# A change to a kernel

A Trainium2 kernel in Tile. Each change is traced through the code before it is run; then its result is given, and at the end why.

## The inputs

From the reference program:

~~~python
D_MODEL = 1024
BATCH = 1
SEQ = 1024
DEPTH = 1
HEAD_DIM = 64
MIX_WIDTH = D_MODEL
SB_WIDTH = MIX_WIDTH // 2
SB_HEADS = SB_WIDTH // HEAD_DIM
DF_V_DIM = 2 * HEAD_DIM
DF_WIDTH = MIX_WIDTH - SB_WIDTH
DF_HEADS = DF_WIDTH // DF_V_DIM
DF_QK_WIDTH = DF_HEADS * 2 * HEAD_DIM
IN_PROJ_WIDTH = 3 * SB_WIDTH + 2 * DF_QK_WIDTH + DF_WIDTH
SCALE = HEAD_DIM ** -0.5
Q_BLOCK = 128
ALIBI_SLOPES = tuple(2.0 ** (-8.0 * (h + 1) / DF_HEADS) for h in range(DF_HEADS))
N_GROUPS = 4
EXPERTS_PER_GROUP = 4
N_EXPERTS = N_GROUPS * EXPERTS_PER_GROUP
TOP_K_IN_GROUP = 2
D_EXPERT = D_MODEL // 2
PLE_DIM = 256
NORM_EPS = 1e-6
kernel_name = 'hymba_stickbreak_diffattn_hmoe_ple'
_drawn_inputs = setup_inputs
def setup_inputs(seed: int = 0) -> dict:
    key = jax.random.key(seed)
    ks = jax.random.split(key, 23)
    f32 = jnp.float32
    def nrm(k, shape, scale):
        return jax.random.normal(k, shape, f32) * scale
    def gain(k, shape):
        return 1.0 + 0.02 * jax.random.normal(k, shape, f32)
    return {
        'x': nrm(ks[0], (BATCH, SEQ, D_MODEL), 1.0),
        'p': nrm(ks[1], (DEPTH, BATCH, SEQ, PLE_DIM), 1.0),
        'g_mix': gain(ks[2], (DEPTH, D_MODEL)),
        'w_in': nrm(ks[3], (DEPTH, D_MODEL, IN_PROJ_WIDTH), D_MODEL ** -0.5),
        'lambda_q1': nrm(ks[4], (DEPTH, HEAD_DIM), 0.1),
        'lambda_k1': nrm(ks[5], (DEPTH, HEAD_DIM), 0.1),
        'lambda_q2': nrm(ks[6], (DEPTH, HEAD_DIM), 0.1),
        'lambda_k2': nrm(ks[7], (DEPTH, HEAD_DIM), 0.1),
        'g_sb_out': gain(ks[8], (DEPTH, SB_WIDTH)),
        'g_df_out': gain(ks[9], (DEPTH, DF_V_DIM)),
        'w_out': nrm(ks[10], (DEPTH, MIX_WIDTH, D_MODEL), MIX_WIDTH ** -0.5),
        'g_ffn': gain(ks[11], (DEPTH, D_MODEL)),
        'w_router_group': nrm(ks[12], (DEPTH, D_MODEL, N_GROUPS), D_MODEL ** -0.5),
        'b_router_group': nrm(ks[13], (DEPTH, N_GROUPS), 0.01),
        'w_router_expert': nrm(ks[14], (DEPTH, D_MODEL, N_EXPERTS), D_MODEL ** -0.5),
        'b_router_expert': nrm(ks[15], (DEPTH, N_EXPERTS), 0.01),
        'w_expert_gate': nrm(ks[16], (DEPTH, N_EXPERTS, D_MODEL, D_EXPERT), D_MODEL ** -0.5),
        'w_expert_up': nrm(ks[17], (DEPTH, N_EXPERTS, D_MODEL, D_EXPERT), D_MODEL ** -0.5),
        'w_expert_down': nrm(ks[18], (DEPTH, N_EXPERTS, D_EXPERT, D_MODEL), D_EXPERT ** -0.5),
        'g_ple': gain(ks[19], (DEPTH, D_MODEL)),
        'w_ple_gate': nrm(ks[20], (DEPTH, D_MODEL, D_MODEL), D_MODEL ** -0.5),
        'w_ple_proj': nrm(ks[21], (DEPTH, PLE_DIM, D_MODEL), PLE_DIM ** -0.5),
        'g_final': gain(ks[22], (D_MODEL,)),
    }
def setup_inputs(seed=0):
    import zlib
    import numpy as np
    out = dict(_drawn_inputs(seed))
    spreads = {}
    factors = {'lambda_q2': 3.162,
     'g_sb_out': 3.092,
     'g_df_out': 3.678,
     'g_ffn': 2.993,
     'b_router_group': 5.89,
     'b_router_expert': 8.0,
     'g_ple': 8.0,
     'g_final': 2.828}
    for name, (base, spread) in spreads.items():
        noise = np.random.default_rng([zlib.crc32(name.encode()), seed]).standard_normal(out[name].shape)
        drawn = base * np.exp(spread * noise) if base else spread * noise
        out[name] = __import__('jax').numpy.asarray(drawn.astype(out[name].dtype))
    for name, factor in factors.items():
        out[name] = (out[name] * factor).astype(out[name].dtype)
    return out
~~~

## The kernel

This version passes the check below. Parts that the changes do not touch are left out, as marked.

~~~python
import math
from contextlib import ExitStack
import concourse.bass as bass
import concourse.tile as tile
from concourse import mybir
FT = mybir.dt.float32
FR = mybir.dt.float32r
BF = mybir.dt.bfloat16
I32 = mybir.dt.int32
AF = mybir.ActivationFunctionType
OP = mybir.AluOpType
AX = mybir.AxisListType.X
PSUM = bass.MemoryType.PSUM
DRAM = bass.MemoryType.DRAM
D = 1024
S = 1024
NB = S // 128
NC = D // 128
EPS = 1e-6
NEG = -1e30
NE = 16
FE = 512
CAP = 192
TROWS = 1152 * NE
def bcast(ap, n):
    return bass.AP(tensor=ap.tensor, offset=ap.offset, ap=[[0, 128], [1, n]])
class Ctx:
    pass
def scatter(k, out, idx, src, before):
    i = k.nc.gpsimd.indirect_dma_start(out=out, out_offset=bass.IndirectOffsetOnAxis(ap=idx, axis=0),
                                       in_=src, in_offset=None)
    for o in before:
        k.tc.declare_no_dep(i.ins, o.ins, reason="other rows")
    before.append(i)
def split(nc, hi, lo, src):
    nc.scalar.activation(hi, src, AF.Copy)
    nc.vector.tensor_tensor(lo, src, hi.bitcast(FT), OP.subtract)
def rstd_of(nc, pool, ss, n, shape, tag):
    v = pool.tile(shape, FT, name="rs_v", tag=tag + "v")
    i = pool.tile(shape, I32, name="rs_i", tag=tag + "i")
    y = pool.tile(shape, FT, name="rs_y", tag=tag + "y")
    t = pool.tile(shape, FT, name="rs_t", tag=tag + "t")
# ... lines 43 to 54 left out
def rmsnorm_rows(nc, pool, out, x, g, junk, tag):
    ss = pool.tile([128, 1], FT, name="ss", tag=tag + "ss")
    nc.scalar.activation(junk, x, AF.Square, accum_out=ss)
    r = rstd_of(nc, pool, ss, D, [128, 1], tag)
    nc.vector.scalar_tensor_tensor(out, x, r, g, op0=OP.mult, op1=OP.mult)
def consts(k, ctx):
    nc, tc = k.nc, k.tc
    pool = ctx.enter_context(tc.tile_pool(name="consts", bufs=1))
    k.cp = pool
    ji = pool.tile([128, 128], I32, name="ji")
    nc.gpsimd.iota(ji, pattern=[[1, 128]], base=0, channel_multiplier=-1)
    k.ident = pool.tile([128, 128], FT, name="ident")
    nc.vector.tensor_scalar(k.ident, ji, 0.0, None, op0=OP.is_equal)
    k.identb = pool.tile([128, 128], BF, name="identb")
    nc.vector.tensor_copy(k.identb, k.ident)
    k.maskb = pool.tile([128, 128], BF, name="maskb")
    nc.vector.tensor_scalar(k.maskb, ji, 0.0, NEG, op0=OP.is_ge, op1=OP.mult)
    k.ones = pool.tile([128, 1], FT, name="ones")
    nc.vector.memset(k.ones, 1.0)
    lq = pool.tile([1, 4, 64], FT, name="lq")
    for i, a in enumerate((k.lambda_q1, k.lambda_k1, k.lambda_q2, k.lambda_k2)):
        nc.sync.dma_start(lq[:, i, :], a)
    lp = pool.tile([1, 2, 64], FT, name="lp")
    ls = pool.tile([1, 2], FT, name="ls")
# ... lines 79 to 82 left out
    lam = pool.tile([1, 1], FT, name="lam1")
    nc.vector.scalar_tensor_tensor(lam, ls[:, 1:2], -k.lam0, ls[:, 0:1], op0=OP.add, op1=OP.subtract)
    k.neglam = pool.tile([128, 1], FT, name="neglam")
    nc.gpsimd.partition_broadcast(k.neglam, lam, channels=128)
def norm_block(k, pa, pp, g, b):
    nc = k.nc
    xt = pa.tile([128, D], FT, name="xt", bufs=3)
# ... lines 90 to 92 left out
    ht = pa.tile([128, D], FT, name="ht", bufs=2)
    rmsnorm_rows(nc, pa, ht, xt, g, ht, "a")
    half, q0 = b // 4, (b % 4) * 128
    for c in range(0, NC, 4):
        ps = pp.tile([128, 4, 128], FT, name="tpa")
# ... lines 98 to 100 left out
def load_w(k, col, eng=None):
    nc = k.nc
    raw = k.wp.tile([128, NC, 128], FT, name="wraw", bufs=2)
    nc.sync.dma_start(raw, k.w_in[0, :, col:col + 128].rearrange("(c p) n -> p c n", p=128))
    hi = k.wp.tile([128, NC, 128], FR, name="whi", bufs=2)
    lo = k.wp.tile([128, NC, 128], FR, name="wlo", bufs=2)
    nc.scalar.activation(hi, raw, AF.Copy)
    (eng or nc.vector).tensor_tensor(lo, raw, hi.bitcast(FT), OP.subtract)
    return hi, lo
def group_items(k, W, spans, evac):
    nc = k.nc
    items = []
    for s0, s1 in spans:
# ... lines 114 to 116 left out
        def mm(c0, s0=s0, s1=s1, half=half, o=o, n=n, st=st):
            if c0 == 0:
                st["ps"] = k.pmm.tile([128, 512], FT, name="mm", bufs=2)
# ... lines 120 to 131 left out
HALVES = ((0, 512), (512, 1024))
QUARTERS = ((0, 256), (256, 512), (512, 768), (768, 1024))
ROWS2 = ((0, 64), (64, 128))
def evac_k(k, P):
    nc = k.nc
    def f(s0, s1, ps):
        s = slice(s0, s1)
        for i, (a, b) in enumerate(ROWS2):
            oa, ob = ROWS2[1 - i]
            nc.scalar.activation(P.K[i][a:b, s], ps[a:b], AF.Copy)
            nc.vector.tensor_tensor(P.K[i][oa:ob, s], ps[a:b], P.K[i][a:b, s].bitcast(FT), OP.subtract)
    return f
def evac_q(k, P, scale):
    nc = k.nc
    def f(s0, s1, ps):
        s = slice(s0, s1)
        for i, (a, b) in enumerate(ROWS2):
            oa, ob = ROWS2[1 - i]
            nc.scalar.activation(P.Qh[i][a:b, s], ps[a:b], AF.Copy, scale=scale)
            nc.vector.scalar_tensor_tensor(P.Ql[i][a:b, s], ps[a:b], scale, P.Qh[i][a:b, s].bitcast(FT),
                                           op0=OP.mult, op1=OP.subtract)
            nc.gpsimd.dma_start(P.Qh[i][oa:ob, s], P.Qh[i][a:b, s])
            nc.gpsimd.dma_start(P.Ql[i][oa:ob, s], P.Ql[i][a:b, s])
    return f
def evac_v(k, P):
    nc = k.nc
    def f(s0, s1, ps):
        n = (s1 - s0) // 128
        b0 = s0 // 128
        vt = k.wk.tile([128, 512], FT, name="vt", bufs=1)
        nc.scalar.activation(vt[:, :n * 128], ps, AF.Copy)
        pt = k.pmm.tile([128, 4, 128], FT, name="mm", bufs=2)
        def turn():
            for j in range(n):
                nc.tensor.transpose(pt[:, j, :], vt[:, j * 128:(j + 1) * 128], k.ident)
            with k.tc.high_priority(offset=k.boost):
                if P.df:
                    split(nc, P.V[:, 0, b0:b0 + n, :], P.V[:, 1, b0:b0 + n, :], pt[:, :n])
                else:
                    p4 = pt.rearrange("p j (h d) -> p j h d", h=2)
                    for h in range(2):
                        split(nc, P.V[:, h, b0:b0 + n, 0:64], P.V[:, h, b0:b0 + n, 64:128], p4[:, :n, h, :])
        P.turns.append(turn)
    return f
def pair(k, p):
    P = Ctx()
# ... lines 178 to 190 left out
def alloc_pair(k, P, pool):
    P.K = [pool.tile([128, S], FR, name=f"K{i}") for i in range(2)]
    P.Qh = [pool.tile([128, S], FR, name=f"Qh{i}") for i in range(2)]
    P.Ql = [pool.tile([128, S], FR, name=f"Ql{i}") for i in range(2)]
    P.V = pool.tile([128, 2, NB, 128], FR, name="V")
def weights_item(k, P, i, eng=None):
    def f():
        P.W[i] = load_w(k, P.cols[i], eng)
    return (0.0, f)
def value_projection(k, P):
    g = group_items(k, lambda: P.W[2], HALVES, evac_v(k, P))
    turn = (0.45, lambda: P.turns.pop(0)())
    return g[:4] + [turn], g[4:] + [turn]
def key_query_projection(k, P):
    items = group_items(k, lambda: P.W[0], HALVES, evac_k(k, P))
    items.append(weights_item(k, P, 2))
    return items + group_items(k, lambda: P.W[1], HALVES, evac_q(k, P, P.qscale))
def chunks_of(n):
    if n <= 512:
        return [(0, n)]
    w = (n // 128 + 1) // 2 * 128
    return [(0, n - w), (n - w, n)]
def scores(k, P, c, i, c0, c1, mask):
    nc = k.nc
    z = k.pz.tile([128, 512], FT, name="z", bufs=3)
    w = c1 - c0
    wm = max(w, 256)
    q = slice(i * 128, (i + 1) * 128)
    nc.tensor.matmul(z[:, :wm], P.Qh[c][:, q], P.K[c][:, c0:c0 + wm], start=True, stop=False)
    nc.tensor.matmul(z[:, :wm], P.Ql[c][:, q], P.K[c][:, c0:c0 + wm], start=False, stop=not mask)
    if mask:
        nc.tensor.matmul(z[:, w - 128:w], k.identb, k.maskb, start=False, stop=True)
    return z[:, :w]
def turn_rows(k, pr, rows, g, W):
    nc = k.nc
    ps = k.ptp.tile([128, 2, 2, 128], FT, name="tp", bufs=2)
    hi = k.wt.tile([128, 2, 2, 128], FR, name="wth")
    lo = k.wt.tile([128, 2, 2, 128], FR, name="wtl")
# ... lines 229 to 233 left out
    with k.tc.high_priority(offset=k.boost):
# ... lines 235 to 242 left out
def sb_row_items(k, P, h, i, out):
# ... lines 244 to 248 left out
    for c0, c1 in reversed(ch):
        def f(c0=c0, c1=c1):
            if c1 == n:
                st["b"] = k.rows.tile([128, S], FT, name="row")
                st["k"] = k.rows.tile([128, S], FT, name="keep", bufs=2)
            beta, keep = st["b"], st["k"]
            z = scores(k, P, h, i, c0, c1, c1 == n)
            nc.scalar.activation(keep[:, c0:c1], z, AF.Sigmoid, scale=-1.0)
            nc.scalar.activation(beta[:, c0:c1], z, AF.Sigmoid)
            if c0 == 0:
                a = keep[:, :n][:, ::-1]
                nc.vector.tensor_tensor_scan(a, a, k.zeros.to_broadcast([128, n]), 1.0, op0=OP.mult, op1=OP.add)
                nc.vector.tensor_tensor(beta[:, :n - 1], beta[:, :n - 1], keep[:, 1:n], OP.mult)
                out.append(beta)
        items.append(((c1 - c0) / 512 * 0.43, f))
    return items
def df_row_items(k, P, i, out):
# ... lines 266 to 271 left out
    for c in range(2):
        st = {}
        for x, (c0, c1) in enumerate(ch):
            def f(c=c, x=x, c0=c0, c1=c1, st=st):
                if x == 0:
                    st["row"] = (k.rows.tile([128, S], FT, name="keep", bufs=2) if c
                                 else k.rows.tile([128, S], FT, name="row"))
                    st["m"] = k.wk.tile([128, 4], FT, name="dfm", bufs=6)
                row, m = st["row"], st["m"]
                z = scores(k, P, c, i, c0, c1, False)
                nc.vector.tensor_tensor_reduce(row[:, c0:c1], z, k.dist[:, off + c0:off + c1], scale=1.0,
                                               scalar=-3e38, op0=OP.add, op1=OP.max, accum_out=m[:, x:x + 1])
                if x < len(ch) - 1:
                    return
                if len(ch) == 2:
                    nc.vector.tensor_tensor(m[:, 0:1], m[:, 0:1], m[:, 1:2], OP.max)
                nc.vector.tensor_scalar(m[:, 2:3], m[:, 0:1], -P.slope, None, op0=OP.mult)
                nc.scalar.activation(row[:, :n], row[:, :n], AF.Exp, scale=P.slope, bias=m[:, 2:3],
                                     accum_out=m[:, 3:4])
                r = k.wk.tile([128, 1], FT, name="dfr", bufs=6)
                nc.vector.reciprocal(r, m[:, 3:4])
                if c == 1:
                    nc.vector.tensor_tensor(r, r, k.neglam, OP.mult)
                es.append(row)
                rs.append(r)
                if c == 0:
                    nc.scalar.activation(row[:, :n], row[:, :n], AF.Copy, scale=r)
                else:
                    nc.vector.scalar_tensor_tensor(es[0][:, :n], row[:, :n], r, es[0][:, :n],
                                                   op0=OP.mult, op1=OP.add)
                    out.append(es[0])
            items.append(((c1 - c0) / 512 * 0.43, f))
    return items
def attend_items(k, P):
# ... lines 306 to 317 left out
    OT = {}
    def value_items(pr, h, rows):
        W = {}
        st = {}
        nj = 2 * pr + 2
        def turn(g):
            turn_rows(k, pr, rows, g, W)
        def value(g):
            if g == 0:
                st["po"] = k.ppv.tile([128, 256], FT, name="pv", bufs=1)
# ... lines 328 to 340 left out
            if h == 0:
                OT[pr] = k.wk.tile([128, 256], FT, name="ot", bufs=3)
            ot = OT[pr]
            with k.tc.high_priority(offset=k.boost):
                if P.df:
                    nc.scalar.activation(ot, po, AF.Copy)
                else:
                    (a, b), (oa, ob) = ROWS2[h], ROWS2[1 - h]
                    t = k.wk.tile([128, 256], FT, name="ofold", bufs=2)
# ... lines 350 to 352 left out
        T = [(0.43, lambda g=g: turn(g)) for g in range(pr + 1)]
        V = [(np * 0.107, lambda g=g: value(g)) for g in range(pr + 1)]
# ... lines 355 to 390 left out
def finish_o(k, ot, P, pr):
# ... lines 392 to 394 left out
    if P.df or P.ch:
        sq = k.wk.tile([128, 256], FT, name="sq", bufs=2)
# ... lines 397 to 405 left out
    ps = k.pz.tile([128, 512], FT, name="z", bufs=3)
    nc.tensor.matmul(ps[0:1, :256], k.ones, sq, start=True, stop=True)
    rw = k.wk.tile([1, 256], FT, name="rw", bufs=2)
    nc.scalar.activation(rw, ps[0:1, :256], AF.Copy)
    nc.sync.dma_start(k.ss_d[max(P.ch - 3, 0):max(P.ch - 3, 0) + 1, q], rw)
def distances(k):
    nc = k.nc
    k.dist = k.ac.tile([128, S], FT, name="sums")
    nc.gpsimd.iota(k.dist, pattern=[[1, S]], base=-(S - 128), channel_multiplier=-1,
                   allow_small_or_imprecise_dtypes=True)
    big = k.rows.tile([128, S], FT, name="row")
    nc.vector.tensor_scalar(big, k.dist, 0.0, NEG, op0=OP.is_gt, op1=OP.mult)
    nc.vector.tensor_tensor(k.dist, k.dist, big, OP.add)
def phase_attention(k):
# ... lines 420 to 423 left out
    hp = k.right.enter_context(tc.tile_pool(name="hT", bufs=1, side="right"))
    k.hT = [[hp.tile([128, NC, 512], FR, name=f"hT{h}{x}") for x in range(2)] for h in range(2)]
    k.wp = k.right.enter_context(tc.tile_pool(name="wp", bufs=2, side="right"))
    k.pmm = k.right.enter_context(tc.tile_pool(name="pmm", bufs=2, space=PSUM, side="right"))
    Ps = [pair(k, p) for p in range(8)]
    with tc.tile_pool(name="pa", bufs=2) as pa, tc.tile_pool(name="pap", bufs=4, space=PSUM) as pp:
        g = pa.tile([128, D], FT, name="gmix", bufs=1)
# ... lines 431 to 435 left out
    pool = lambda name, bufs, **kw: st.enter_context(
        tc.tile_pool(name=name, bufs=bufs, reuse_waits="tile", **kw))
# ... lines 438 to 443 left out
    qk.append(qk0.enter_context(tc.tile_pool(name="qk0", bufs=1, reuse_waits="tile")))
# ... lines 445 to 447 left out
    k.zeros = c1.tile([128, 1], FT, name="zeros")
    nc.gpsimd.memset(k.zeros, 0.0)
    k.sums = c1.tile([128, S], FT, name="sums")
    P = Ps[0]
# ... lines 452 to 459 left out
    for p in range(8):
        P = Ps[p]
# ... lines 462 to 486 left out
class OutPhase:
    def __init__(self, k):
# ... lines 489 to 491 left out
        pool = lambda name, bufs, **kw: self.st.enter_context(
            tc.tile_pool(name=name, bufs=bufs, reuse_waits="tile", side="right", **kw))
# ... lines 494 to 496 left out
        k.py = pool("py", 2, space=PSUM)
        self.gn = gn = wk.tile([128, NC], FT, name="gn", bufs=1)
# ... lines 499 to 502 left out
        self.gf = wk.tile([128, D], FT, name="gffn", bufs=1)
# ... lines 504 to 508 left out
    def bank(self, tag):
        k = self.k
        shape = [128, 512]
        if k.shared:
            return (k.pz.tile(shape, FT, name="z", bufs=3) if tag == "sm"
                    else k.ptp.tile(shape, FT, name="tp", bufs=2))
        return self.pb.tile(shape, FT, name="d" + tag, bufs=2)
    def own_banks(self):
        self.pb = self.st.enter_context(self.k.tc.tile_pool(name="db", bufs=2, space=PSUM, reuse_waits="tile"))
    def weights(self):
        k, nc = self.k, self.k.nc
        self.whi, self.wlo = [], []
        for c in range(NC):
            raw = self.wk.tile([128, D], FT, name="woraw", bufs=1)
            nc.sync.dma_start(raw, k.w_out[0, c * 128:(c + 1) * 128, :])
            self.whi.append(self.wo.tile([128, D], FR, name=f"woh{c}"))
            self.wlo.append(self.wo.tile([128, D], FR, name=f"wol{c}"))
            nc.scalar.activation(self.whi[c], raw, AF.Copy)
            nc.gpsimd.tensor_tensor(self.wlo[c], raw, self.whi[c].bitcast(FT), OP.subtract)
    def scales(self, qt):
        k, nc, wk = self.k, self.k.nc, self.wk
        ms = wk.tile([128, 2, 5], FT, name="ssn")
        with nc.allow_non_contiguous_dma(reason="rows to columns"):
            for bb in range(2):
                b = 2 * qt + bb
                nc.sync.dma_start(ms[:, bb, :], k.ss_d[:, b * 128:(b + 1) * 128].rearrange("c p -> p c"))
        nc.vector.tensor_scalar(ms[:, :, 0], ms[:, :, 0], 0.25, None, op0=OP.mult)
        self.rs[qt] = rstd_of(nc, wk, ms, 128, [128, 2, 5], "o")
    def normed(self, b):
# ... lines 538 to 541 left out
        raw = wk.tile([128, NC, 128], FT, name="oraw", bufs=2)
# ... lines 543 to 554 left out
        oh = wk.tile([128, NC, 128], FR, name="onh")
        ol = wk.tile([128, NC, 128], FR, name="onl")
        split(nc, oh, ol, raw)
        self.O[b] = oh, ol
    def proj_items(self, b):
        k, nc = self.k, self.k.nc
        st = {}
        def mm(hf, c0):
            oh, ol = self.O[b]
            f = slice(hf * 512, (hf + 1) * 512)
            if hf == 0 and c0 == 0:
                self.X1[b] = xt = self.wk.tile([128, D], FT, name="xt2", bufs=2)
                nc.sync.dma_start(xt, k.x[0, b * 128:(b + 1) * 128, :])
            if c0 == 0:
                st["ps"] = k.py.tile([128, 512], FT, name="y")
# ... lines 570 to 579 left out
    def items(self, b):
        pre = []
        if b == 0:
            pre.append((0.5, lambda: self.normed(0)))
        p = self.proj_items(b)
        if b + 1 < NB:
            p.insert(1, (0.5, lambda: self.normed(b + 1)))
        if b:
            p.insert(5, (2.7, lambda: self.tail(b - 1)))
        return pre + p
    def tail(self, b):
        k, nc, wk = self.k, self.k.nc, self.wk
        h2 = wk.tile([128, D], FT, name="h2", bufs=1)
        rmsnorm_rows(nc, wk, h2, self.X1[b], self.gf, h2, "d")
        nc.sync.dma_start(k.h2_d[b * 128:(b + 1) * 128, :], h2)
        hT = wk.tile([128, NC, 128], FT, name="h2T", bufs=1)
        for c in range(0, NC, 4):
            tp = self.bank("t")
            for j in range(4):
                nc.tensor.transpose(tp[:, j * 128:(j + 1) * 128], h2[:, (c + j) * 128:(c + j + 1) * 128], k.ident)
            nc.scalar.activation(hT[:, c:c + 4, :], tp.rearrange("p (c q) -> p c q", c=4), AF.Copy)
        lg = self.bank("sm")
        for c in range(NC):
            nc.tensor.matmul(lg[0:20, 0:128], k.wr[:, c, :], hT[:, c, :], start=(c == 0), stop=(c == NC - 1))
        lt = wk.tile([20, 128], FT, name="lt", bufs=1)
        nc.vector.tensor_copy(lt, lg[0:20, 0:128])
        lp = self.bank("sm")
        nc.tensor.transpose(lp[:, 0:20], lt, k.ident[0:20, 0:20])
        route(k, b, lp)
def route_consts(k):
    nc = k.nc
    p = k.cp
    k.wr = k.rt.tile([128, NC, 20], FT, name="wr", bufs=1)
    with nc.allow_non_contiguous_dma(reason="router weights"):
        nc.sync.dma_start(k.wr[:, :, 0:4], k.w_router_group[0].rearrange("(c p) n -> p c n", p=128))
        nc.sync.dma_start(k.wr[:, :, 4:20], k.w_router_expert[0].rearrange("(c p) n -> p c n", p=128))
    k.br = k.rt.tile([128, 20], FT, name="br", bufs=1)
    nc.sync.dma_start(k.br[:, 0:4], bcast(k.b_router_group, 4))
    nc.sync.dma_start(k.br[:, 4:20], bcast(k.b_router_expert, 16))
    io = k.rt.tile([128, 16], FT, name="io", bufs=1)
    nc.gpsimd.iota(io, pattern=[[1, 16]], base=0, channel_multiplier=0, allow_small_or_imprecise_dtypes=True)
    k.io = io
    k.wt16 = k.rt.tile([128, 16], FT, name="wt16", bufs=1)
    nc.vector.tensor_scalar(k.wt16, io, -1.0, 16.0, op0=OP.mult, op1=OP.add)
    k.acum = k.rt.tile([128, 16], BF, name="acum", bufs=1)
    nc.vector.memset(k.acum, 0.0)
    k.tri = k.rt.tile([128, 128], BF, name="tri", bufs=1)
    k.onesb = k.rt.tile([128, 128], BF, name="onesb", bufs=1)
    ji = k.rt.tile([128, 128], I32, name="ji2", bufs=1)
# ... lines 629 to 631 left out
    k.tok = k.rt.tile([128, 2, NB], I32, name="tok", bufs=1)
    nc.gpsimd.iota(k.tok, pattern=[[S, 2], [128, NB]], base=0, channel_multiplier=1)
def pick(k, sc, m, n, wts):
    nc, rt = k.nc, k.rt
    v = rt.tile([128, n], FT, name="pk_v", bufs=3)
    vm = rt.tile([128, 1], FT, name="pk_m", bufs=6)
    oh = rt.tile([128, n], FT, name="pk_o", bufs=6)
    nc.vector.scalar_tensor_tensor(v, sc, m, wts, op0=OP.is_equal, op1=OP.mult)
    nc.vector.reduce_max(vm, v, axis=AX)
    nc.vector.tensor_scalar(oh, v, vm, None, op0=OP.is_equal)
    return oh, vm
def route(k, b, lp):
    nc, rt = k.nc, k.rt
    col = lambda nm: rt.tile([128, 1], FT, name=nm, bufs=2)
    L = rt.tile([128, 20], FT, name="L")
    nc.vector.tensor_tensor(L, lp[:, 0:20], k.br, OP.add)
    G, E = L[:, 0:4], L[:, 4:20]
# ... lines 649 to 651 left out
    eg = rt.tile([128, 4], FT, name="eg")
# ... lines 653 to 656 left out
    pen = rt.tile([128, 4], FT, name="pen")
    nc.vector.tensor_scalar(pen, og, 1.0, 1e30, op0=OP.subtract, op1=OP.mult)
    Lm = rt.tile([128, 16], FT, name="Lm")
    nc.vector.tensor_tensor(Lm.rearrange("p (g e) -> p g e", g=4), E.rearrange("p (g e) -> p g e", g=4),
# ... lines 661 to 664 left out
    L2 = rt.tile([128, 16], FT, name="L2")
# ... lines 666 to 668 left out
    d, e21, den = col("dd"), col("e21"), col("den")
    nc.vector.tensor_tensor(d, m2, m1, OP.subtract)
    nc.scalar.activation(e21, d, AF.Exp)
    nc.vector.tensor_scalar(den, e21, 1.0, None, op0=OP.add)
# ... lines 673 to 675 left out
    A = rt.tile([128, 16], BF, name="A")
# ... lines 677 to 681 left out
    for i, (o, v) in enumerate(((o1, v1), (o2, v2))):
        j16 = rt.tile([128, 16], FT, name="j16")
        r = col("rk")
        nc.vector.scalar_tensor_tensor(j16, rk[:, 0:16], 16.0, o, op0=OP.mult, op1=OP.mult, accum_out=r)
        sl = rt.tile([128, 1], I32, name="slot", bufs=4)
        nc.vector.scalar_tensor_tensor(sl, r, 16.0, v, op0=OP.add, op1=OP.subtract)
        scatter(k, k.table, sl[:, 0:1], k.tok[:, i, b:b + 1], k.table_writes)
def route_tail(k):
    nc, rt, cp = k.nc, k.rt, k.cp
    k.put = cp.tile([128, NE], I32, name="put")
    nc.sync.dma_start(k.put, k.table[0:128 * NE, :].rearrange("(r e) o -> r (e o)", e=NE))
    k.puto = cp.tile([CAP - 128, NE], I32, name="puto")
    nc.sync.dma_start(k.puto, k.table[128 * NE:CAP * NE, :].rearrange("(r e) o -> r (e o)", e=NE))
    k.idxo = cp.tile([128, NE // 2], I32, name="idxo")
    k.idx = cp.tile([128, NE], I32, name="idx")
    ov = k.table[128 * NE:CAP * NE, :].rearrange("(r e t) o -> r e (t o)", e=NE // 2, t=2)
    with nc.allow_non_contiguous_dma(reason="token ids"):
        for t in range(2):
            nc.sync.dma_start(k.idxo[64 * t:64 * t + 64, :], ov[:, :, t])
    nc.vector.tensor_scalar(k.idx, k.put, S - 1, None, op0=OP.bitwise_and)
    nc.vector.tensor_scalar(k.idxo, k.idxo, S - 1, None, op0=OP.bitwise_and)
    cnt = k.bank("sm")
    nc.tensor.matmul(cnt[:, 0:16], k.onesb, k.acum, start=True, stop=True)
    n = rt.tile([128, 16], FT, name="cn_n", bufs=1)
    nc.vector.tensor_copy(n, cnt[:, 0:16])
    thr = rt.tile([128, 7], FT, name="cn_t", bufs=1)
    nc.gpsimd.iota(thr, pattern=[[128, 7]], base=CAP, channel_multiplier=0, allow_small_or_imprecise_dtypes=True)
    cmp = rt.tile([128, 16, 7], FT, name="cn_c", bufs=1)
    nc.vector.tensor_tensor(cmp, n[:, :, None].to_broadcast([128, 16, 7]),
                            thr[:, None, :].to_broadcast([128, 16, 7]), OP.is_gt)
    c = rt.tile([128, 16], FT, name="cn_x", bufs=1)
    nc.vector.reduce_sum(c, cmp, axis=AX)
    ce = rt.tile([128, 16], FT, name="cn_e", bufs=1)
    z = rt.tile([128, 1], FT, name="cn_z", bufs=1)
    nc.vector.memset(z, 0.0)
    nc.vector.tensor_tensor_scan(ce, c, z.to_broadcast([128, 16]), 0.0, op0=OP.add, op1=OP.add)
    M = rt.tile([128, 16, 16], FT, name="cn_m", bufs=1)
    nc.vector.tensor_tensor(M, ce[:, None, :].to_broadcast([128, 16, 16]),
                            k.io[:, :, None].to_broadcast([128, 16, 16]), OP.is_le)
    k.ek = cp.tile([128, 16], FT, name="ek")
    nc.vector.reduce_sum(k.ek, M, axis=AX)
    nc.vector.tensor_tensor(M, M, c[:, None, :].to_broadcast([128, 16, 16]), OP.mult)
    cs = rt.tile([128, 16], FT, name="cn_s", bufs=1)
    nc.vector.reduce_sum(cs, M, axis=AX)
    pid = rt.tile([128, 1], FT, name="cn_p", bufs=1)
    nc.gpsimd.iota(pid, pattern=[[1, 1]], base=CAP, channel_multiplier=1, allow_small_or_imprecise_dtypes=True)
    sk = rt.tile([128, 16], FT, name="cn_k", bufs=1)
    nc.vector.tensor_tensor(sk, k.io, cs, OP.subtract)
    nc.vector.tensor_scalar(sk, sk, 128.0, pid, op0=OP.mult, op1=OP.add)
    k.sk = cp.tile([128, 16], I32, name="sk")
    nc.vector.scalar_tensor_tensor(k.sk, sk, 16.0, k.ek, op0=OP.mult, op1=OP.add)
    k.nk = cp.tile([1, 1], I32, name="nk")
    nc.vector.tensor_copy(k.nk, ce[0:1, 15:16])
def phase_ple(k):
    nc = k.nc
    pl = k.ppp
    wh, wl = pl.tile([128, 2, D], FR, name="plh"), pl.tile([128, 2, D], FR, name="pll")
    for c in range(2):
        raw = pl.tile([128, D], FT, name="plraw", bufs=2)
        nc.sync.dma_start(raw, k.w_ple_proj[0, c * 128:(c + 1) * 128, :])
        split(nc, wh[:, c], wl[:, c], raw)
    for b in range(NB):
        pt = pl.tile([128, 256], FT, name="pin", bufs=2)
        nc.sync.dma_start(pt, k.p[0, 0, b * 128:(b + 1) * 128, :])
        tp = k.bank("t").rearrange("p (c q) -> p c q", c=4)
        for j in range(2):
            nc.tensor.transpose(tp[:, j, :], pt[:, j * 128:(j + 1) * 128], k.ident)
        ph, pw = (pl.tile([128, 2, 128], FR, name=n, bufs=2) for n in ("pTh", "pTl"))
        split(nc, ph, pw, tp[:, 0:2])
        o = pl.tile([128, D], FT, name="ppo", bufs=2)
        for hf in range(2):
            f = slice(hf * 512, (hf + 1) * 512)
            ps = k.py.tile([128, 512], FT, name="y")
            for c in range(2):
                nc.tensor.matmul(ps, ph[:, c], wh[:, c, f], start=(c == 0), stop=False)
                nc.tensor.matmul(ps, ph[:, c], wl[:, c, f], start=False, stop=False)
                nc.tensor.matmul(ps, pw[:, c], wh[:, c, f], start=False, stop=(c == 1))
            nc.scalar.activation(o[:, f], ps, AF.Copy)
        nc.sync.dma_start(k.pp_d[b * 128:(b + 1) * 128, :], o)
class Moe:
    def __init__(self, k):
        self.k, self.st = k, ExitStack()
        self.wp = self.pool("mw", 2, side="right")
        self.xp = self.pool("mx", 2, side="right")
        self.pt = self.pool("mtp", 2, space=PSUM, side="right")
        self.XT, self.W, self.Wd = {}, {}, {}
    def pool(self, name, bufs, **kw):
        return self.st.enter_context(self.k.tc.tile_pool(name=name, bufs=bufs, reuse_waits="tile", **kw))
    def banks(self):
        self.pgu = self.pool("mgu", 2, space=PSUM)
        self.py = self.pool("mpy", 1, space=PSUM)
    def fetch(self, idx):
        k = self.k
        xr = self.xp.tile([128, D], FT, name="xr", bufs=3)
        k.nc.gpsimd.indirect_dma_start(out=xr, out_offset=None, in_=k.h2_d,
                                       in_offset=bass.IndirectOffsetOnAxis(ap=idx, axis=0))
        return xr
    def tokens(self, xr, places):
        k, nc = self.k, self.k.nc
        for c in range(0, NC, 4):
            tp = self.pt.tile([128, 4, 128], FT, name="mt")
            for j in range(4):
                nc.tensor.transpose(tp[:, j, :], xr[:, (c + j) * 128:(c + j + 1) * 128], k.ident)
            for e, lo, n, p0 in places:
                hi, bl = self.XT[e]
                s = (slice(None), slice(c, c + 4), slice(lo, lo + n))
                src = tp[:, :, p0:p0 + n]
                with k.tc.high_priority(offset=150):
                    nc.scalar.activation(hi[s], src, AF.Copy)
                    nc.vector.tensor_tensor(bl[s], src, hi[s].bitcast(FT), OP.subtract)
    def new_x(self, e):
        self.XT[e] = (self.xp.tile([128, NC, CAP], FR, name="xh", bufs=2),
                      self.xp.tile([128, NC, CAP], BF, name="xbl", bufs=2))
    def prepare(self, e):
        k = self.k
        if e % 2 == 0:
            self.new_x(e)
            self.new_x(e + 1)
            self.tokens(self.fetch(k.idxo[:, e // 2:e // 2 + 1]), [(e, 128, 64, 0), (e + 1, 128, 64, 64)])
        self.tokens(self.fetch(k.idx[:, e:e + 1]), [(e, 0, 128, 0)])
    def weights(self, i):
        k, nc, wp = self.k, self.k.nc, self.wp
        e, f = divmod(i, 4)
        W = []
        for w, nm in ((k.w_expert_gate, "g"), (k.w_expert_up, "u")):
            raw = wp.tile([128, NC, 128], FT, name="mraw" + nm)
            nc.sync.dma_start(raw, w[0, e, :, f * 128:(f + 1) * 128].rearrange("(c p) n -> p c n", p=128))
            hi = wp.tile([128, NC, 128], FR, name="mhi" + nm)
            bl = wp.tile([128, NC, 128], BF, name="mbl" + nm)
            nc.scalar.activation(hi, raw, AF.Copy)
            nc.vector.tensor_tensor(bl, raw, hi.bitcast(FT), OP.subtract)
            W.append((hi, bl))
        self.W[i] = W
    def weights_down(self, i):
        k, nc, wp = self.k, self.k.nc, self.wp
        e, f = divmod(i, 4)
        raw = wp.tile([128, D], FT, name="mrawd")
        nc.sync.dma_start(raw, k.w_expert_down[0, e, f * 128:(f + 1) * 128, :])
        wh, wl = wp.tile([128, D], FR, name="mdh"), wp.tile([128, D], BF, name="mdl")
        nc.scalar.activation(wh, raw, AF.Copy)
        nc.vector.tensor_tensor(wl, raw, wh.bitcast(FT), OP.subtract)
        self.Wd[i] = wh, wl
    def gate_up(self, i, between, wait):
        nc, xp = self.k.nc, self.xp
        xh, xl = self.XT[i // 4]
        xv = top(xh)
        ps = self.pgu.tile([128, 2, CAP], FT, name="gu")
        for x, (hi, bl) in enumerate(self.W.pop(i)):
            hv = top(hi)
            for c in range(NC):
                if between and x * NC + c >= wait:
                    between.pop(0)()
                nc.tensor.matmul(ps[:, x], hi[:, c], xh[:, c], start=(c == 0), stop=False)
                nc.tensor.matmul(ps[:, x], hv[:, c], xl[:, c], start=False, stop=False)
                nc.tensor.matmul(ps[:, x], bl[:, c], xv[:, c], start=False, stop=(c == NC - 1))
        with self.k.tc.high_priority(offset=150):
            sg = xp.tile([128, CAP], FT, name="sg")
            nc.scalar.activation(sg, ps[:, 0], AF.Silu)
            nc.vector.tensor_tensor(sg, sg, ps[:, 1], OP.mult)
            hh, hl = xp.tile([128, CAP], FR, name="hidh", bufs=3), xp.tile([128, CAP], BF, name="hidl", bufs=3)
            nc.scalar.activation(hh, sg, AF.Copy)
            nc.vector.tensor_tensor(hl, sg, hh.bitcast(FT), OP.subtract)
        return hh, hl
    def down(self, i, hid, ya, yb):
        mm = self.k.nc.tensor.matmul
        f = i % 4
        wh, wl = self.Wd.pop(i)
        hh, hl = hid
        hv, wv = top(hh), top(wh)
        first, last = f == 0, f == 3
        out = []
        for hf in range(2):
            s = slice(hf * 512, (hf + 1) * 512)
            a, b = ya[hf], yb[hf]
            out += [
                lambda s=s, a=a: mm(a, hh[:, 0:128], wh[:, s], start=first, stop=False),
                lambda s=s, a=a: mm(a, hv[:, 0:128], wl[:, s], start=False, stop=False),
                lambda s=s, a=a: mm(a, hl[:, 0:128], wv[:, s], start=False, stop=last),
                lambda s=s, b=b: mm(b[0:64], hh[:, 128:CAP], wh[:, s], start=first, stop=False),
                lambda s=s, b=b: (mm(b[0:64], hv[:, 128:CAP], wl[:, s], start=False, stop=last),
                                  mm(b[64:128], hl[:, 128:CAP], wv[:, s], start=first, stop=last)),
            ]
        return out
    def finish(self, e, ya, yb):
        k, nc, xp = self.k, self.k.nc, self.xp
        oa = xp.tile([128, D], FT, name="yo")
        ob = xp.tile([128, D], FT, name="yo")
        with k.tc.high_priority(offset=150):
            for hf in range(2):
                s = slice(hf * 512, (hf + 1) * 512)
                if hf:
                    nc.vector.tensor_copy(oa[:, s], ya[hf])
                else:
                    nc.scalar.activation(oa[:, s], ya[hf], AF.Copy)
                nc.scalar.activation(ob[0:64, s], yb[hf][64:128], AF.Copy)
                nc.vector.tensor_tensor(ob[0:64, s], ob[0:64, s], yb[hf][0:64], OP.add)
        scatter(k, k.y_d, k.put[:, e:e + 1], oa, k.y_writes)
        scatter(k, k.y_d, k.puto[:, e:e + 1], ob[0:64], k.y_writes)
    def start(self):
        self.weights(0)
        self.weights(1)
        self.weights_down(0)
        self.weights_down(1)
        self.prepare(0)
    def run(self):
        n = 4 * NE
        hid = {0: self.gate_up(0, [], 0)}
        y = {}
        for i in range(1, n + 2):
            if i + 1 < n:
                self.weights(i + 1)
                self.weights_down(i + 1)
            if i % 4 == 1 and i // 4 + 1 < NE:
                self.prepare(i // 4 + 1)
            do, f = [], 0
            if i >= 2:
                j = i - 2
                e, f = divmod(j, 4)
                if f == 0:
                    if e >= NE - NC:
                        final_weights(self.k, e - (NE - NC))
                    y[e] = [[self.py.tile([128, 512], FT, name=f"y{nm}{h}") for h in range(2)] for nm in "ab"]
                do = self.down(j, hid.pop(j), *y[e])
            if i < n:
                hid[i] = self.gate_up(i, do, (6, 3, 3, 0)[f])
            for g in do:
                g()
            if i >= 2 and f == 3:
                self.finish(e, *y.pop(e))
        self.st.close()
def top(t):
    v = t.bitcast(BF)
    if len(t.shape) == 2:
        return v.rearrange("p (n two) -> p n two", two=2)[:, :, 1]
    return v.rearrange("p c (n two) -> p c n two", two=2)[:, :, :, 1]
def phase_rest(k):
    nc, tc = k.nc, k.tc
    with tc.tile_pool(name="rs", bufs=1) as sp, tc.tile_pool(name="rp", bufs=1, space=PSUM) as pp:
        it = sp.tile([128, 12], FT, name="it")
# ... lines 921 to 923 left out
        wd = k.w_expert_down[0].rearrange("e f d -> (e f) d")
        off = lambda ap: bass.IndirectOffsetOnAxis(ap=ap, axis=0)
        with tc.For_i(0, n, 1) as i:
            ek = sp.tile([128, 1], FT, name="r_e")
            nc.vector.tensor_copy(ek, k.ek[:, bass.ds(i, 1)])
            sl = sp.tile([128, 1], I32, name="r_s")
            nc.vector.tensor_copy(sl, k.sk[:, bass.ds(i, 1)])
            b1 = sp.tile([128, 2], FT, name="r_b")
            nc.vector.tensor_scalar(b1[:, 0:1], ek, float(D), None, op0=OP.mult)
            nc.vector.tensor_scalar(b1[:, 1:2], ek, float(FE), None, op0=OP.mult)
            wi = sp.tile([128, 12], I32, name="r_w")
            nc.vector.tensor_scalar(wi[:, 0:8], it[:, 0:8], b1[:, 0:1], None, op0=OP.add)
            nc.vector.tensor_scalar(wi[:, 8:12], it[:, 0:4], b1[:, 1:2], None, op0=OP.add)
            ti = sp.tile([128, 1], I32, name="r_t")
            nc.gpsimd.indirect_dma_start(out=ti, out_offset=None, in_=k.table, in_offset=off(sl[:, 0:1]))
            tg = sp.tile([128, 1], I32, name="r_g")
            nc.vector.tensor_scalar(tg, ti, S - 1, None, op0=OP.bitwise_and)
            xr = sp.tile([128, D], FT, name="r_x")
            nc.gpsimd.indirect_dma_start(out=xr, out_offset=None, in_=k.h2_d, in_offset=off(tg[:, 0:1]))
            xT = sp.tile([128, NC, 128], FT, name="r_xT")
            for c in range(0, NC, 4):
                tp = pp.tile([128, 4, 128], FT, name="r_tp")
                for j in range(4):
                    nc.tensor.transpose(tp[:, j, :], xr[:, (c + j) * 128:(c + j + 1) * 128], k.ident)
                nc.vector.tensor_copy(xT[:, c:c + 4], tp)
            ps = [pp.tile([128, FE], FT, name=f"r_p{x}") for x in range(2)]
            for c in range(NC):
                for x, w in enumerate((wg, wu)):
                    t = sp.tile([128, FE], FT, name="r_wt", bufs=3)
                    nc.gpsimd.indirect_dma_start(out=t, out_offset=None, in_=w, in_offset=off(wi[:, c:c + 1]))
                    nc.tensor.matmul(ps[x], xT[:, c], t, start=(c == 0), stop=(c == NC - 1))
            hid = sp.tile([128, FE], FT, name="r_h")
            nc.scalar.activation(hid, ps[0], AF.Silu)
            nc.vector.tensor_tensor(hid, hid, ps[1], OP.mult)
            hT = sp.tile([128, 4, 128], FT, name="r_hT")
            tp = pp.tile([128, 4, 128], FT, name="r_tp")
            for j in range(4):
                nc.tensor.transpose(tp[:, j, :], hid[:, j * 128:(j + 1) * 128], k.ident)
            nc.vector.tensor_copy(hT, tp)
            yo = sp.tile([128, D], FT, name="r_o")
            y = [pp.tile([128, 512], FT, name=f"r_y{h}") for h in range(2)]
            for f in range(4):
                t = sp.tile([128, D], FT, name="r_wd", bufs=2)
# ... lines 967 to 972 left out
def final_weights(k, c):
    nc = k.nc
    if c == 0:
        k.fw = k.left.enter_context(k.tc.tile_pool(name="fw", bufs=1, reuse_waits="tile"))
        k.fwh, k.fwl = [], []
    raw = k.fw.tile([128, D], FT, name="fraw", bufs=1)
    nc.sync.dma_start(raw, k.w_ple_gate[0, c * 128:(c + 1) * 128, :])
    k.fwh.append(k.fw.tile([128, D], FR, name=f"fwh{c}"))
    k.fwl.append(k.fw.tile([128, D], FR, name=f"fwl{c}"))
    split(nc, k.fwh[c], k.fwl[c], raw)
def phase_final(k):
    nc, tc = k.nc, k.tc
    with tc.tile_pool(name="fk", bufs=2, reuse_waits="tile") as wk, \
            tc.tile_pool(name="fp", bufs=4, space=PSUM, reuse_waits="tile") as pp:
        gp = wk.tile([128, D], FT, name="gple", bufs=1)
        nc.sync.dma_start(gp, bcast(k.g_ple, D))
        gl = wk.tile([128, D], FT, name="gfin", bufs=1)
        nc.sync.dma_start(gl, bcast(k.g_final, D))
        X2, H = {}, {}
        def front(b):
            rows = slice(b * 128, (b + 1) * 128)
            x2 = wk.tile([128, D], FT, name="x2", bufs=4)
            nc.sync.dma_start(x2, k.x1_d[rows, :])
            for i in range(2):
                yg = wk.tile([128, D], FT, name="yg", bufs=4)
                nc.sync.dma_start(yg, k.y_d[i * S + b * 128:i * S + (b + 1) * 128, :])
                nc.vector.scalar_tensor_tensor(x2, yg, k.wts[:, i, b:b + 1], x2, op0=OP.mult, op1=OP.add)
            h3 = wk.tile([128, D], FT, name="h3")
            rmsnorm_rows(nc, wk, h3, x2, gp, h3, "f")
            hh, hl = (wk.tile([128, NC, 128], FR, name=n, bufs=3) for n in ("h3h", "h3l"))
            for c in range(0, NC, 4):
                tp = pp.tile([128, 4, 128], FT, name="ft")
                for j in range(4):
                    nc.tensor.transpose(tp[:, j, :], h3[:, (c + j) * 128:(c + j + 1) * 128], k.ident)
                split(nc, hh[:, c:c + 4], hl[:, c:c + 4], tp)
            X2[b], H[b] = x2, (hh, hl)
        def gate(b):
            hh, hl = H[b]
            pt = wk.tile([128, D], FT, name="ppi")
            nc.sync.dma_start(pt, k.pp_d[b * 128:(b + 1) * 128, :])
            gt = wk.tile([128, D], FT, name="gt")
            for hf in range(2):
                f = slice(hf * 512, (hf + 1) * 512)
                ps = pp.tile([128, 512], FT, name="fy")
                for c in range(NC):
# ... lines 1018 to 1020 left out
                nc.scalar.activation(gt[:, f], ps, AF.Sigmoid)
                nc.vector.tensor_tensor(gt[:, f], gt[:, f], pt[:, f], OP.mult)
                nc.vector.tensor_tensor(gt[:, f], X2[b][:, f], gt[:, f], OP.add)
            o = wk.tile([128, D], FT, name="fo")
# ... lines 1025 to 1032 left out
def hybrid_kernel(tc, ins, out, dbg={}):
# ... lines 1034 to 1040 left out
    with ExitStack() as ctx:
        k.dp = ctx.enter_context(tc.tile_pool(name="dram", bufs=1, space=DRAM))
        dram = lambda n, s, t=FT: dbg[n] if n in dbg else k.dp.tile(s, t, name=n + "_d")
# ... lines 1044 to 1050 left out
        zt = k.cp.tile([128, TROWS // 128], I32, name="zt")
# ... lines 1052 to 1056 left out
        k.wts = k.cp.tile([128, 2, NB], FT, name="wts")
        out = phase_attention(k)
        with tc.tile_pool(name="ple", bufs=1, reuse_waits="tile") as k.ppp:
# ... lines 1060 to 1070 left out
_INS = ['x', 'p', 'g_mix', 'w_in', 'lambda_q1', 'lambda_k1', 'lambda_q2', 'lambda_k2', 'g_sb_out', 'g_df_out',
        'w_out', 'g_ffn', 'w_router_group', 'b_router_group', 'w_router_expert', 'b_router_expert',
        'w_expert_gate', 'w_expert_up', 'w_expert_down', 'g_ple', 'w_ple_gate', 'w_ple_proj', 'g_final']
_OUTS = [((1, 1024, 1024), 'float32')]
def kernel(**inputs):
# ... lines 1076 to 1082 left out
    for name in _INS:
        a = _np.ascontiguousarray(inputs[name])
        arrays[f"in_{name}_dram"] = a
        args[name] = nc.dram_tensor(f"in_{name}_dram", a.shape, _mybir.dt.from_np(a.dtype),
                                    kind="ExternalInput").ap()
    outs = []
    for i, (shape, dtype) in enumerate(_OUTS):
        dt = _mybir.dt.from_np(_np.dtype(dtype))
        outs.append(nc.dram_tensor(f"out_{i}_dram", shape, dt, kind="ExternalOutput").ap())
    with _tile.TileContext(nc) as tc:
        hybrid_kernel(tc, args, outs[0])
    r = _run(nc, [arrays], core_ids=[0])
    return r.results[0]["out_0_dram"]
~~~

## The check

Each version is built for the chip and then run in the instruction-level simulator with its race detector on. The run must end, and the outputs must be finite and agree with the reference within bounds. A version can fail by a data race, a semaphore race, a deadlock, NaN or inf, wrong values, a read of memory that it has not written, or a refusal by the build. The simulator fills memory that was never written with NaN and refuses most reads of bytes that still belong to an earlier tile. Tile gives a tile its slot at its first write; tiles of one tag take their slots in the order in which the code first writes them, while other ready work may be reordered; a deadlock over slots is found when the kernel is built. The race detector takes semaphore waits and drains, with what follows from them, as order. Queue order serves between TensorE's matmuls and transposes, except in the row-tile case below; on another engine it does not order a compute instruction's write after an earlier compute instruction's read, whatever the distance. It also counts as data races, when nothing orders them, two engines on one PSUM bank and 32-partition quadrant, reads included; two matmuls from different row tiles of one tiling mode into one bank and quadrant; and two Pool instructions in which different Q7 cores both read or both write the same 16 partitions, the cores being counted from each operand's start partition. A wait on an engine's compute instruction covers its earlier compute instructions. Most reads of SBUF or PSUM bytes last written under another tensor's name are refused, padding included.

## Change 1, to the kernel above

~~~diff
--- before.py
+++ after.py
@@ -776,29 +776,33 @@
         k.nc.gpsimd.indirect_dma_start(out=xr, out_offset=None, in_=k.h2_d,
                                        in_offset=bass.IndirectOffsetOnAxis(ap=idx, axis=0))
         return xr
-    def tokens(self, xr, places):
+    def turn(self, xr, places, c):
         k, nc = self.k, self.k.nc
-        for c in range(0, NC, 4):
-            tp = self.pt.tile([128, 4, 128], FT, name="mt")
-            for j in range(4):
-                nc.tensor.transpose(tp[:, j, :], xr[:, (c + j) * 128:(c + j + 1) * 128], k.ident)
-            for e, lo, n, p0 in places:
-                hi, bl = self.XT[e]
-                s = (slice(None), slice(c, c + 4), slice(lo, lo + n))
-                src = tp[:, :, p0:p0 + n]
-                with k.tc.high_priority(offset=150):
-                    nc.scalar.activation(hi[s], src, AF.Copy)
-                    nc.vector.tensor_tensor(bl[s], src, hi[s].bitcast(FT), OP.subtract)
+        tp = self.pt.tile([128, 4, 128], FT, name="mt")
+        for j in range(4):
+            nc.tensor.transpose(tp[:, j, :], xr[:, (c + j) * 128:(c + j + 1) * 128], k.ident)
+        for e, lo, n, p0 in places:
+            hi, bl = self.XT[e]
+            s = (slice(None), slice(c, c + 4), slice(lo, lo + n))
+            src = tp[:, :, p0:p0 + n]
+            with k.tc.high_priority(offset=150):
+                nc.scalar.activation(hi[s], src, AF.Copy)
+                nc.vector.tensor_tensor(bl[s], src, hi[s].bitcast(FT), OP.subtract)
     def new_x(self, e):
         self.XT[e] = (self.xp.tile([128, NC, CAP], FR, name="xh", bufs=2),
                       self.xp.tile([128, NC, CAP], BF, name="xbl", bufs=2))
     def prepare(self, e):
         k = self.k
+        todo = []
+        main = self.fetch(k.idx[:, e:e + 1])
         if e % 2 == 0:
             self.new_x(e)
             self.new_x(e + 1)
-            self.tokens(self.fetch(k.idxo[:, e // 2:e // 2 + 1]), [(e, 128, 64, 0), (e + 1, 128, 64, 64)])
-        self.tokens(self.fetch(k.idx[:, e:e + 1]), [(e, 0, 128, 0)])
+            rest = self.fetch(k.idxo[:, e // 2:e // 2 + 1])
+            places = [(e, 128, 64, 0), (e + 1, 128, 64, 64)]
+            todo += [lambda c=c: self.turn(rest, places, c) for c in (0, 4)]
+        todo += [lambda c=c: self.turn(main, [(e, 0, 128, 0)], c) for c in (0, 4)]
+        return todo
     def weights(self, i):
         k, nc, wp = self.k, self.k.nc, self.wp
         e, f = divmod(i, 4)
@@ -821,7 +825,7 @@
         nc.scalar.activation(wh, raw, AF.Copy)
         nc.vector.tensor_tensor(wl, raw, wh.bitcast(FT), OP.subtract)
         self.Wd[i] = wh, wl
-    def gate_up(self, i, between, wait):
+    def gate_up(self, i, between):
         nc, xp = self.k.nc, self.xp
         xh, xl = self.XT[i // 4]
         xv = top(xh)
@@ -829,8 +833,8 @@
         for x, (hi, bl) in enumerate(self.W.pop(i)):
             hv = top(hi)
             for c in range(NC):
-                if between and x * NC + c >= wait:
-                    between.pop(0)()
+                if x * NC + c in between:
+                    between.pop(x * NC + c)()
                 nc.tensor.matmul(ps[:, x], hi[:, c], xh[:, c], start=(c == 0), stop=False)
                 nc.tensor.matmul(ps[:, x], hv[:, c], xl[:, c], start=False, stop=False)
                 nc.tensor.matmul(ps[:, x], bl[:, c], xv[:, c], start=False, stop=(c == NC - 1))
@@ -882,17 +886,19 @@
         self.weights(1)
         self.weights_down(0)
         self.weights_down(1)
-        self.prepare(0)
+        for f in self.prepare(0):
+            f()
     def run(self):
         n = 4 * NE
-        hid = {0: self.gate_up(0, [], 0)}
+        todo = []
+        hid = {0: self.gate_up(0, {})}
         y = {}
         for i in range(1, n + 2):
             if i + 1 < n:
                 self.weights(i + 1)
                 self.weights_down(i + 1)
             if i % 4 == 1 and i // 4 + 1 < NE:
-                self.prepare(i // 4 + 1)
+                todo = self.prepare(i // 4 + 1)
             do, f = [], 0
             if i >= 2:
                 j = i - 2
@@ -902,10 +908,16 @@
                         final_weights(self.k, e - (NE - NC))
                     y[e] = [[self.py.tile([128, 512], FT, name=f"y{nm}{h}") for h in range(2)] for nm in "ab"]
                 do = self.down(j, hid.pop(j), *y[e])
+            w = (6, 4, 4, 0)[f]
+            at = {w + x: g for x, g in enumerate(do)}
+            for x in {2: (1, 4), 3: (1, 15)}.get(i % 4, ()):
+                if todo:
+                    assert x not in at
+                    at[x] = todo.pop(0)
             if i < n:
-                hid[i] = self.gate_up(i, do, (6, 3, 3, 0)[f])
-            for g in do:
-                g()
+                hid[i] = self.gate_up(i, at)
+            for x in sorted(at):
+                at[x]()
             if i >= 2 and f == 3:
                 self.finish(e, *y.pop(e))
         self.st.close()
~~~

### Trace

1. The diff, hunk by hunk.
 - `tokens` becomes `turn(xr, places, c)`: one half (c = 0 or 4). It touches PSUM tag "mt" (2 buffers) and writes `xh`/`xbl`.
 - `prepare` fetches `main` first, then `rest` (tag "xr", 3 buffers), and returns closures instead of running them.
 - `gate_up` takes a dict keyed by step number 0 to 15.
 - `start` runs the four closures of `prepare(0)` at once.
 - `run` keeps `todo`, builds `at` from `w = (6, 4, 4, 0)[f]`, and adds turns at keys 1 and 4 (i%4 = 2) or 1 and 15 (i%4 = 3).

2. Do any keys collide or get lost? `down` returns five lambdas per half, so ten items. For i%4 = 2, j = i-2 has f = 0 and w = 6, which gives keys 6..15; turns take 1 and 4. For i%4 = 3, f = 1 and w = 4 give 4..13; turns take 1 and 15. For i%4 = 0, f = 2 gives 4..13. For i%4 = 1, f = 3 gives 0..9. The step number `x * NC + c` covers 0..15, so every key is met, and `assert x not in at` never fires. At i = 1, `do` is empty and `at` is {}.

3. Is the order inside `do` kept? Keys rise with the index, so each y accumulation still begins with its `start=first` matmul and ends with `stop=last`. The two halves of `b` lie at partitions 0:64 and 64:128, so they are different quadrants; the Trainium skill's PSUM page says that a starting matmul clears bits only in its bank and in the quadrants it writes. That relation is untouched.

4. Tail trips. i = 64: f = 2 and `i < n` is false, so `for x in sorted(at): at[x]()` runs keys 4..13 in order. i = 65: j = 63, f = 3, keys 0..9 run, then `finish(15)`. At i = 62 and 63 `todo` is empty, since 61//4+1 = 16 fails the prepare test; `if todo` guards the pop. Nothing is left over, and nothing runs twice: `gate_up` pops from the same dict object that the later loop walks.

5. Are all turns run before the block is read? i = 1: `prepare(1)`, odd, two turns, both popped at i = 2; expert 1 is first read by `gate_up(4)` at i = 4. i = 5: `prepare(2)`, four turns: two at i = 6 (rest), two at i = 7 (main); first read by `gate_up(8)` at i = 8. i = 9: `prepare(3)`, two turns at i = 10; read at i = 12. i = 57: `prepare(15)`, two turns at i = 58; read at i = 60. Each list is empty before the next `todo = ...` replaces it, so no turn is dropped.

6. Is every byte of `xh` and `xbl` written? `rest` writes columns 128..191 of e and e+1, and `main` of each expert writes columns 0..127, for c = 0:4 and 4:8. Together that fills [128, 8, 192] before the reads in step 5. NaN from unwritten memory has no place to enter here.

7. Closures. `lambda c=c` binds c; `rest`, `places`, `main` and `e` are locals of one `prepare` call and are not reassigned afterwards. `self.XT` is keyed by expert, and `new_x` runs before the closures do. No stale binding results.

8. Could the two `xh` slots now deadlock? Tag "xh" has 2 buffers. In `prepare(2)`, XT[2] follows XT[0], last read by `gate_up(3)`. XT[3] needs the slot of XT[1], whose last reads are in `gate_up(7)`. The rest turn c = 0 at i = 6 writes XT[3], so that write must follow all of `gate_up(7)`. Both "mt" tiles (rest c = 0, c = 4) stay held until then. The main turns, now inside `gate_up(7)` at keys 1 and 15, need an "mt" slot and hence must also follow `gate_up(7)`.

9. Does `gate_up(7)` depend on any of those? It reads XT[1], its W tiles, and a "gu" slot freed by the sg/hidden instructions of `gate_up(5)`; none uses "mt" or XT[2]/XT[3]. The interleaved down matmuls need hidden tiles and y banks, also independent. So the transposes and their copies can wait while the other ready matmuls go ahead. The code before the change issued all these turns at i = 5, ahead of `gate_up(5)`, `(6)` and `(7)`, and so needed strictly more reordering of the same edges. The dependency graph has no added cycle; only the program position moves later. For odd experts the slot is already held, and no wait of this kind arises.

10. First-write order within tags. "xh"/"xbl": XT[2] then XT[3] in the first rest turn, later XT[4], XT[5]; the same as before. "mt": rest 0, rest 4, main 0, main 4; the same. "xr" changes: main0, rest0, main1, main2, rest2, main3. With three slots, main2 and rest2 reuse those of main0 and rest0 (transposes finished in `start`), and main3 reuses main1's, whose transposes come at i = 2. main4 at i = 13 reuses rest2's, whose transposes come at i = 6. No fetch waits on a turn that is written later in the code.

11. Could a held Pool fetch block a scatter that something needs? For an "xr" slot, fetches wait on earlier transposes, which rest on `gate_up(4e-1)`-type work. `finish(0)` issues its scatters at i = 5, behind the fetches of `prepare(2)`; those wait for turns run in `start`. At i = 9 main3 waits for turns of i = 2. Neither waits on anything the scatters release, so this does not close into a loop.

12. PSUM hazards. The turns put fp32 transposes between matmuls of an open "gu" accumulation. The transpose writes an "mt" bank, and two live PSUM tiles have separate banks, so the group's written bits survive. The copies from "mt" by ScalarE then VectorE touch the same bank, but the VectorE subtract reads `hi` written by the ScalarE copy, so the dependency orders that pair. With two places, the second ScalarE read and first VectorE read share a bank; bank-level tracking within one tensor serializes them, as the tracker covers any same-bank pair of two engines.

13. Legality and space: no new operand shape, engine or tile size appears, and buffer counts are unchanged. Omitted lines (`phase_attention`, `route`, `hybrid_kernel`) hold the call of `start`; `k.idx` and `k.idxo` are both written in `route_tail`, so the swapped fetch order adds no new producer.

14. Weighing: no definite fault was found. The riskiest new access is the main-turn transpose inside `gate_up(7)` waiting for an "mt" slot that only `gate_up(7)`'s end can release; `xh, xl = self.XT[i // 4]` (expert 1, not 2 or 3) closes it, because those matmuls do not need the turn. The forecast is that the version passes, with a small remainder for a slot deadlock.

Verdict before the run: it passes the check (chance of passing: 91 in 100).

### Result

The version passed the check.

## Why change 1 passed

A near version read memory that it had not written, or went out of bounds:

~~~text
RuntimeError: Attempt to read data for psum tensor yb1_8625 (id: 578) accessed memory that's potentially conflicting with
  - pv_6398 (line 327, 
~~~

From that version to this one:

~~~diff
--- before.py
+++ after.py
@@ -911,7 +911,8 @@
             w = (6, 4, 4, 0)[f]
             at = {w + x: g for x, g in enumerate(do)}
-            for x in ((1, 14) if i % 4 in (2, 3) else ()):
+            for x in {2: (1, 4), 3: (1, 15)}.get(i % 4, ()):
                 if todo:
-                    at[x if f else x + 1] = todo.pop(0)
+                    assert x not in at
+                    at[x] = todo.pop(0)
             if i < n:
                 hid[i] = self.gate_up(i, at)
~~~

The fragile place is the dict `at`, where one key holds one closure. `down` returns ten items. At i%4 = 2, f = 0 and `w` is 6, so they fill keys 6..15. The passing version puts turns at 1 and 4 there. At i%4 = 3 the items fill 4..13 and the turns take 1 and 15. `assert x not in at` guards both cases, and `x * NC + c in between` reaches all of 0..15.

The near version computed `x if f else x + 1` from (1, 14). With f = 0 that gives 2 and 15, so the turn at 15 replaced the tenth item, already at i = 2. That item is the last lambda for half 1. It holds the only `start=first` matmul into `b[64:128]` of `yb1`. The later matmuls there have `start=False`, and `finish` reads `yb[hf][64:128]`.

The message fits: a read of `yb1_8625` met bytes of `pv_6398`, an earlier tile. Which reader tripped is not named; likely it is the next accumulating matmul or the copy in `finish`.

The deciding rule comes from the code (an assignment to an occupied key drops the closure) and from the checker's refusal of bytes of an earlier tile. The PSUM page adds that a matmul without `first_mm` accumulates where stale bits are set, so the near version would likely give wrong sums on a chip (not run).

The trace in hindsight. Step 2 decided it: it counted keys 6..15 and 4..13 against turns at 1, 4 and 1, 15, the exact place where the near version fell. Step 3 kept the start order. Recounted: ten items per `down`, sixteen steps per `gate_up`, every `todo` empty before the next `prepare`, and the "xr" order of step 10 all hold. Step 14 ranks the slot wait in `gate_up(7)` as the riskiest place, while the near run shows the key overlap to be the one that broke. The pass settles, for build and simulator, the slot doubt of steps 8 to 11. Step 13 leaned on left-out lines for the call of `start`.

To carry over. When interleaved work is scheduled by dict keys, list the occupied keys for each trip and check that no added key overwrites one, above all the entry holding a PSUM region's only starting matmul.
